# A change to a kernel

A Trainium2 kernel in Tile. Each change is traced through the code before it is run; then its result is given, and at the end why.

## The inputs

From the reference program:

~~~python
D_MODEL = 1024
BATCH = 1
SEQ = 256
DEPTH = 2
N_MIXERS = 2
A_CONFIGS = ((128, 1), (512, 4), (2048, 16))
A_GROUPS = len(A_CONFIGS)
A_HEADS = 16
A_HEAD_DIM = D_MODEL // A_HEADS
A_WIDTH = A_HEADS * A_HEAD_DIM
N_BUCKETS = 32
MAX_DISTANCE = 2048
B_HEADS = 4
B_DK = D_MODEL // 2 // B_HEADS
B_DV = D_MODEL // B_HEADS
B_QK = B_HEADS * B_DK
B_V = B_HEADS * B_DV
B_GATE_RANK = 16
B_TAU = 16.0
B_CHUNK = 64
B_IN = 2 * B_QK + B_V + B_GATE_RANK + B_V
D_FF = 2816
CONV_W = 3
EPS = 1e-6
NEG_INF = -1e30
N_A = (DEPTH + 1) // 2
N_B = DEPTH // 2
kernel_name = "hybrid_dilated_gla_convffn"
_drawn_inputs = setup_inputs
def setup_inputs(seed: int = 0) -> dict:
    key = jax.random.key(seed)
    ks = jax.random.split(key, 24)
    f32 = jnp.float32
    nrm = lambda k, shape, s: jax.random.normal(k, shape, f32) * s
    D = D_MODEL
    return {
        "x": nrm(ks[0], (BATCH, SEQ, D), 1.0),
        "c": nrm(ks[1], (BATCH, D), 1.0),
        "w_in_a": nrm(ks[2], (N_A, D, A_GROUPS * 3 * A_WIDTH), D ** -0.5),
        "w_out_a": nrm(ks[3], (N_A, A_WIDTH, D), A_WIDTH ** -0.5),
        "rel_bias": nrm(ks[4], (N_BUCKETS, A_GROUPS * A_HEADS), 0.5),
        "w_in_b": nrm(ks[5], (N_B, D, B_IN), D ** -0.5),
        "w_gate_b": nrm(ks[6], (N_B, B_GATE_RANK, B_QK), B_GATE_RANK ** -0.5),
        "b_gate_b": nrm(ks[7], (N_B, B_QK), 0.1),
        "gnorm_b": 1.0 + nrm(ks[8], (N_B, B_DV), 0.02),
        "w_out_b": nrm(ks[9], (N_B, B_V, D), B_V ** -0.5),
        "norm_mix": 1.0 + nrm(ks[10], (DEPTH, D), 0.02),
        "norm_ffn": 1.0 + nrm(ks[11], (DEPTH, D), 0.02),
        "w_ada": nrm(ks[12], (DEPTH, D, 6 * D), 0.5 * D ** -0.5),
        "b_ada": nrm(ks[13], (DEPTH, 6 * D), 0.02),
        "w_up": nrm(ks[14], (DEPTH, D, 2 * D_FF), D ** -0.5),
        "conv_w": nrm(ks[15], (DEPTH, CONV_W, 2 * D_FF), CONV_W ** -0.5),
        "conv_b": nrm(ks[16], (DEPTH, 2 * D_FF), 0.02),
        "w_down": nrm(ks[17], (DEPTH, D_FF, D), D_FF ** -0.5),
        "norm_final": 1.0 + nrm(ks[18], (D,), 0.02),
    }
def setup_inputs(seed=0):
    import zlib
    import numpy as np
    out = dict(_drawn_inputs(seed))
    spreads = {}
    factors = {'b_gate_b': 6.001,
     'gnorm_b': 8.0,
     'norm_mix': 6.756,
     'norm_ffn': 6.659,
     'conv_b': 6.834,
     'norm_final': 2.894}
    for name, (base, spread) in spreads.items():
        noise = np.random.default_rng([zlib.crc32(name.encode()), seed]).standard_normal(out[name].shape)
        drawn = base * np.exp(spread * noise) if base else spread * noise
        out[name] = __import__('jax').numpy.asarray(drawn.astype(out[name].dtype))
    for name, factor in factors.items():
        out[name] = (out[name] * factor).astype(out[name].dtype)
    return out
~~~

## The kernel

This version passes the check below. Parts that the changes do not touch are left out, as marked.

~~~python
import math
from contextlib import ExitStack, contextmanager
import numpy as np
import concourse.bass as bass
import concourse.tile as tile
from concourse import mybir
from concourse.masks import make_identity
from concourse._compat import with_exitstack
F32 = mybir.dt.float32
EXP_LN = "natural_log_exp_and_others"
F32R = mybir.dt.float32r
U32 = mybir.dt.uint32
AF = mybir.ActivationFunctionType
ALU = mybir.AluOpType
P = 128
D = 1024
T = 256
KT = D // P
E = 64
NPAIR = 8
NG = 3
FF = 2816
NFF = FF // P
NH_B = 4
CH = 64
EPS = 1e-6
NEG = -1e30
CONFIGS = ((128, 1), (512, 4), (2048, 16))
N_BUCKETS = 32
MAX_DISTANCE = 2048
ROWS = ((0, 512), (2, 128), (1, 128))
NROW = 768
KEYS = T + 2 * CH
C_BADA = 0
C_NMIX = C_BADA + 96
C_NFFN = C_NMIX + 16
C_NFIN = C_NFFN + 16
C_BG = C_NFIN + 8
C_GN = C_BG + 4
C_CW = C_GN + 2
C_CB = C_CW + 2 * 3 * 44
C_END = C_CB + 2 * 44
ADA_ORDER = [x for kt in range(KT) for x in ((0, kt), (1, kt))]
# ... lines 44 to 47 left out
def trunk(ctx: ExitStack, tc: tile.TileContext, I, out):
    nc = tc.nc
    PSUM = bass.MemoryType.PSUM
    const = ctx.enter_context(tc.tile_pool(name="const", bufs=1))
    state = ctx.enter_context(tc.tile_pool(name="state", bufs=1))
    wraw = ctx.enter_context(tc.tile_pool(name="wraw", bufs=4))
    wspl = ctx.enter_context(tc.tile_pool(name="wspl", bufs=3))
    tmp = ctx.enter_context(tc.tile_pool(name="tmp", bufs=3))
    psum = ctx.enter_context(tc.tile_pool(name="psum", bufs=2, space=PSUM))
    dram = ctx.enter_context(tc.tile_pool(name="dram", bufs=1, space=bass.MemoryType.DRAM))
    cycle = iter("pstspsts" * 1000)
    def bank(name="ps", tag=None):
        tag = tag or next(cycle)
        return psum.tile([P, 512], F32, tag=tag, name=name, bufs={"p": 2, "s": 4, "t": 2}[tag])
    mm = nc.tensor.matmul
    def exp_ln_after(last):
        with tc.issue_after(last.ins):
            nc.scalar.preload_act_table_set(EXP_LN)
    c_row = wspl.tile([P, 2048], F32, tag="whi", name="c_row")
    nc.scalar.dma_start(c_row[:1, :D], I["c"])
    x_all = state.tile([P, KT, T], F32, name="x_all")
    x = [x_all[:, kt, :] for kt in range(KT)]
    for i in range(2):
        nc.sync.dma_start(x_all[:, 4 * i : 4 * i + 4, :], I["xR"][:, 4 * i : 4 * i + 4, :])
    small = const.tile([P, C_END], F32, name="small")
    nc.scalar.dma_start(small[:, :C_CW], I["small"][:, :C_CW])
    tab = const.tile([33, 48], F32, name="tab")
    nc.scalar.dma_start(tab[:32, :], I["rel_bias"])
    nc.vector.memset(tab[32:33, :], 1.0)
    oh = wspl.tile([P, 2048], F32, tag="whi", name="oh")
    nc.scalar.dma_start(oh[:33, :NROW], I["onehot"])
    def col(at):
        return small[:, at : at + 1]
    ones_d = const.tile([P, P], F32, name="ones_d")
    nc.vector.memset(ones_d, 1.0 / D)
    eps = const.tile([P, 1], F32, name="eps")
    nc.vector.memset(eps, EPS)
    ident = const.tile([P, P], F32, name="ident")
    make_identity(nc, ident)
    one_b = const.tile([P, 32], F32, name="one_b")
    def scale_terms(sub):
        at = C_BADA + 24 * sub + 8
        b = small[:, at : at + 96].rearrange("p (l k) -> p l k", l=2)[:, :, 0:KT]
        g = small[:, (C_NMIX, C_NFFN)[sub] :][:, 0:16].rearrange("p (l k) -> p l k", l=2)
        return nc.vector.scalar_tensor_tensor(one_b[:, 16 * sub : 16 * sub + 16].rearrange("p (l k) -> p l k", l=2), b, 1.0, g,
                                              op0=ALU.add, op1=ALU.mult)
    c_bc = const.tile([P, D], F32, name="c_bc")
    for n in range(2):
        ps = bank("cb", "t")
        last_c = mm(ps, ones_d[:1, :], c_row[:1, 512 * n : 512 * n + 512], start=True, stop=True)
        silu = nc.scalar.activation(c_bc[:, 512 * n : 512 * n + 512], ps, AF.Silu, scale=float(D))
    mod = {}
    def ada_chunk(l, n, dmas=1):
        raw = wraw.tile([P, 2048], F32, tag="raw", name="ada_raw")
        for i in range(dmas):
            c = slice(2048 * i // dmas, 2048 * (i + 1) // dmas)
            nc.sync.dma_start(raw[:, c], I["w_ada"][l, n][:, c])
        for s in range(2):
            piece, kt = ADA_ORDER[2 * n + s]
            dot = tmp.tile([P, 1], F32, tag="dot", name="dot", bufs=4)
            w = raw[:, D * s : D * s + D]
            nc.vector.tensor_tensor_reduce(
                w, w, c_bc, op0=ALU.mult, op1=ALU.add, scale=1.0, scalar=0.0, accum_out=dot,
            )
            m = state.tile([P, 1], F32, tag=f"mod{l}{piece}{kt}", name="mod")
            b = col(C_BADA + 48 * l + 8 * piece + kt)
            if piece in (1, 4):
                g = col((C_NMIX if piece == 1 else C_NFFN) + 8 * l + kt)
                b1 = (16 if piece == 4 else 0) + 8 * l + kt
                last = nc.scalar.activation(m, dot, AF.Identity, scale=g, bias=one_b[:, b1 : b1 + 1])
            else:
                last = nc.scalar.activation(m, dot, AF.Identity, bias=b)
            mod[l, piece, kt] = m
        return last
    last_load, copied, last_lo = [None], [None], [None]
    def split(src, n, dmas=1, after=((), ()), late=(), low=()):
        raw = wraw.tile([P, 2048], F32, tag="raw", name="raw")
        for i in range(dmas):
            c = slice(n * i // dmas, n * (i + 1) // dmas)
            last_load[0] = nc.sync.dma_start(raw[:, c], src[:, c])
        hi = wspl.tile([P, 2048], F32R, tag="whi", name="whi")
        lo = wspl.tile([P, 2048], F32R, tag="wlo", name="wlo")
        for i in range(0, n, n // 2):
            c = slice(i, i + n // 2)
            with behind(*after[i > 0]):
                copied[0] = nc.scalar.copy(hi[:, c], raw[:, c])
        for i in range(0, n, n // 2):
            c = slice(i, i + n // 2)
            with behind(*(late if i else low)):
                last_lo[0] = nc.vector.tensor_tensor(lo[:, c], raw[:, c], hi[:, c].bitcast(F32), op=ALU.subtract)
        return hi, lo
    def mm3(ps, a, b, start, stop):
        mm(ps, a[0], b[0], start=start, stop=False)
        mm(ps, a[0], b[1], start=False, stop=False)
        return mm(ps, a[1], b[0], start=False, stop=stop)
    def hpart(name, dt, n=KT):
        return [state.tile([P, T], dt, tag=f"{name}{k}", name=name) for k in range(n)]
    norm_ops = []
    def rstd_of(squares, n=D, tag=None):
        ps = bank("ms", tag)
        for i, sq in enumerate(squares):
            a = mm(ps[:, :T], ones_d, sq, start=(i == 0), stop=(i == len(squares) - 1))
        ln = tmp.tile([P, T], F32, tag="ln", name="ln", bufs=2)
        nc.scalar.activation(ln, ps[:, :T], AF.Ln, bias=eps[:, 0:1], scale=D / n)
        r = tmp.tile([P, T], F32, tag="rstd", name="rstd", bufs=2)
        norm_ops[:] = a, nc.scalar.activation(r, ln, AF.Exp, scale=-0.5)
        return r
    sums = {}
    def add_square(kt):
        sq = tmp.tile([P, T], F32, tag="sq", name="sq")
        i = nc.scalar.activation(sq, x[kt], AF.Square)
        def add(part, other):
            acc = tmp.tile([P, T], F32, tag="sqacc", name="sqacc")
            last_sum[:] = [(nc.gpsimd if kt < 3 else nc.vector).tensor_tensor(acc, sums[part], other, op=ALU.add)]
            sums[part] = acc
        part = 2 if kt < 3 else kt // 7
        if kt in (0, 3, 7):
            sums[part] = sq
        else:
            add(part, sq)
        if kt == 5:
            add(0, sums[2])
            sixth[1:] = last_sum
        if kt < 6:
            squared[0] = i
    def shift(pool, columns):
        pad = pool.tile([P, columns], F32, tag=f"pad{len(pads)}", name="pad")
        pads.append(pad)
# ... lines 176 to 179 left out
    def by_residue(ap):
        return ap.rearrange("p (i r) -> p r i", r=4)
    def in_order(ap):
        return ap.rearrange("p (r i) -> p i r", r=4)
    def grouped(ap):
        return ap.rearrange("p (r i) -> p r i", r=4)
    def as_tokens(ap):
        return ap.rearrange("p (i r) -> p i r", r=4)
# ... lines 188 to 190 left out
    def behind(*those):
        with ExitStack() as st:
            for i in those:
                st.enter_context(tc.issue_after(i.ins))
            yield
    def normed(l, sub, r, kt):
        xr = tmp.tile([P, T], F32, tag="xr", name="xr")
        a, sh = mod[l, 3 * sub + 1, kt], mod[l, 3 * sub, kt]
        nc.vector.scalar_tensor_tensor(xr, x[kt], a[:, 0:1], r, op0=ALU.mult, op1=ALU.mult)
        hi, lo = h_hi[kt][:, :], h_lo[kt][:, :]
        i = nc.scalar.activation(hi, xr, AF.Identity, bias=sh[:, 0:1])
        j = nc.vector.scalar_tensor_tensor(
            lo, xr, sh[:, 0:1], hi.bitcast(F32), op0=ALU.add, op1=ALU.subtract
        )
        chain[kt] = chain[7] = i, j
        return h_hi[kt], h_lo[kt]
    def keep_warm(n):
        ps = bank("warm")
        for i in range(n):
            mm(ps[:, :P], ones_d, ones_d, start=True, stop=True)
    early_x = [state.tile([P, T + 16], F32, tag=f"ex{k}", name="early_x") for k in range(KT)]
    last_x, last_sum = [None, None], []
    def shift_columns(l, sub):
        with behind(*chain[7]):
            for kt in range(KT):
                nc.scalar.copy(early_x[kt][:, T : T + 1], mod[l, 3 * sub, kt])
    sixth = [None]
    def scale(l, sub, kt):
        i = nc.scalar.mul(early_x[kt][:, 0:T], x[kt], mod[l, 3 * sub + 1, kt][:, 0:1])
        if kt == 5:
            sixth[:1] = [i]
    def load_early(src):
        early = wraw.tile([P, 2048], F32, tag="raw", name="raw")
        nc.sync.dma_start(early[:, 0 : KT * P], src[:, 0 : KT * P])
        return early
    def all_normed(l, sub, tag, early):
        ps = bank("early", tag)
        def products(tiles):
            for kt in tiles:
                mm(ps[:, 0 : T + 1], early[:, P * kt : P * kt + P], early_x[kt][:, 0 : T + 1],
                   start=(kt == 0), stop=(kt == KT - 1))
        products(range(2))
        r = rstd_of([sums[0], sums[1]], tag="p")
        with behind(norm_ops[0]):
            products(range(2, KT))
        def whole(out):
            dot = tmp.tile([P, 1], F32, tag="dot", name="dot", bufs=4)
            nc.scalar.copy(dot, ps[:, T : T + 1])
            nc.vector.tensor_tensor(out, ps[:, 0:T], r, op=ALU.mult)
            nc.scalar.activation(out, out, AF.Identity, bias=dot[:, 0:1])
            return out
        return [normed(l, sub, r, kt) for kt in range(KT)], whole
    def residual(l, sub, kt, ps):
        g = mod[l, 3 * sub + 2, kt]
        with behind(*(last_sum if kt == 7 else ())):
            i = last_x[kt // 7] = nc.vector.scalar_tensor_tensor(x[kt], ps, g[:, 0:1], x[kt], op0=ALU.mult, op1=ALU.add)
        if kt < 6:
            squared[1] = i
    def parts(w, at, n=P):
        return w[0][:, at : at + n], w[1][:, at : at + n]
    rows_d = dram.tile([16, NROW], F32, name="rows_d")
    at_pool = tc.tile_pool(name="att", bufs=2)
    att = at_pool.__enter__()
    shift(att, 24)
    rows = att.tile([16, NROW], F32, tag="pt", name="rows")
    def load_bias(u):
        r, both = rows_d[:, :], []
        for hh in range(2):
            b = att.tile([P, KEYS + 2], F32, tag=f"bias{hh}", name="bias")
            at = r.offset + (2 * u + hh) * NROW
            for odd in range(2):
                own = slice(CH * odd, CH * odd + CH)
                nc.sync.dma_start(b[own, 2 * CH :], bass.AP(r.tensor, at + odd, [[4, CH], [1, T + 2]]))
                nc.sync.dma_start(b[own, 0 : 2 * CH].rearrange("p (g x) -> p g x", g=2),
                                  bass.AP(r.tensor, at + 512, [[1, CH], [P, 2], [1, CH]]))
            both.append(b[:, :])
        return both
    sq = wspl.tile([P, 2048], F32, tag="wlo", name="sq").rearrange("p (k t) -> p k t", k=KT)
    with behind(last_c):
        keep_warm(4)
    nc.vector.tensor_tensor(sq[:, 0:4, :], x_all[:, 0:4, :], x_all[:, 0:4, :], op=ALU.mult)
    with behind(silu):
        for i in (4, 6):
            last_sq = nc.scalar.activation(sq[:, i : i + 2, :], x_all[:, i : i + 2, :], AF.Square)
    for n in (0, 4):
        for m in (2, 1):
            last_add = nc.vector.tensor_tensor(sq[:, n : n + m, :], sq[:, n : n + m, :], sq[:, n + m : n + 2 * m, :], op=ALU.add)
        if n == 0:
            with behind(last_add):
                last_add = scale_terms(0)
    exp_ln_after(last_sq)
    r = rstd_of([sq[:, 0, :], sq[:, 4, :]])
    rows_ps, at = [], 0
    with behind(norm_ops[0]):
        keep_warm(3)
        for i, (g, n) in enumerate(ROWS):
            c = slice(at, at + n)
            ps = bank("rows", "tts"[i])[:16, 0:n]
            rows_ps.append((ps, c))
            mm(ps, tab[:, 16 * g : 16 * g + 16], oh[:33, c], start=True, stop=True)
            at += n
    first = norm_ops[1], last_add
    w0, h = [], []
    for kt in range(KT):
        with behind(*first):
            term = ada_chunk(0, kt, dmas=1 if kt else 2)
        h.append(normed(0, 0, r, kt))
        if kt:
            w0.append(split(I["w0"][kt], 15 * P))
        else:
            with behind(chain[0][1]):
                w0.append(split(I["w0"][kt], 15 * P, 2, after=((term,), (chain[0][0],))))
            with behind(copied[0]):
                for ps, c in rows_ps:
                    nc.scalar.copy(rows[:, c], ps)
            first = (last_lo[0],)
        if kt == 1:
            scale_terms(1)
    with tc.issue_after(last_load[0].ins):
        nc.sync.dma_start(rows_d, rows)
# ... lines 311 to 313 left out
    def next_ada():
        if rest:
            ada_chunk(*rest.pop(0))
    heads = [slice(E * hh, E * hh + E) for hh in range(2)]
    def scores(q, k):
        s = [bank("s", "s") for _ in range(4)]
        for h in range(2):
            n = T + 2 * h
            for i, (a, b) in enumerate(((0, 0), (1, 0), (0, 1))):
                for hh, e in enumerate(heads):
                    last = mm(s[2 * h + hh][:, 0:n], q[0][a][e, P * h : P * h + P], k[0][b][e, 0:n], start=(i == 0), stop=(i == 2))
        own_keys = [(h, g, hh, odd) for h in range(2) for g in (1, 2) for hh, odd in ((0, 0), (1, 1), (0, 1), (1, 0))]
        with behind(last):
            for h, g, hh, odd in own_keys:
                at = T + 2 * h + CH * (g - 1)
                e, to = heads[hh], slice(CH * odd, CH * odd + CH)
                own = slice(P * h + CH * odd, P * h + CH * odd + CH)
                last = mm(s[2 * h + hh][to, at : at + CH], q[g][e, own], k[g][e, own], start=True, stop=True)
        return s, last
    def probabilities(s, bias):
        m = tmp.tile([P, 16], F32, tag="m", name="m")
        normed_p = []
        prob = [att.tile([P, KEYS + 2], F32, tag="prob", name="prob", bufs=6) for _ in range(4)]
        for i in range(4):
            h, b = i // 2, bias[i % 2]
            n = KEYS + 2 * h
            back = bass.AP(b.tensor, b.offset + n - 1, [b.ap[0], [-1, n]])
            nc.vector.tensor_tensor_reduce(
                prob[i][:, 0:n], s[i][:, 0:n], back,
                op0=ALU.add, op1=ALU.max, scale=1.0, scalar=-3e38, accum_out=m[:, i : i + 1],
            )
        for h in range(2):
            rs, n = slice(2 * h, 2 * h + 2), KEYS + 2 * h
            nc.vector.tensor_scalar(m[:, 4:8][:, rs], m[:, 0:4][:, rs], -1.0, None, op0=ALU.mult)
            for i in (2 * h, 2 * h + 1):
                c = prob[i][:, 0:n]
                nc.scalar.activation(c, c, AF.Exp, bias=m[:, 4 + i : 5 + i], accum_out=m[:, 8 + i : 9 + i])
            nc.vector.reciprocal(m[:, 12:16][:, rs], m[:, 8:12][:, rs])
            for i in (2 * h, 2 * h + 1):
                f = m[:, 12 + i : 13 + i]
                pn = att.tile([P, KEYS], F32, tag="pn", name="pn", bufs=4)
                nc.vector.tensor_scalar(grouped(pn[:, 0:T]), by_residue(prob[i][:, 0:T]), f, None, op0=ALU.mult)
                nc.vector.tensor_scalar(pn[:, T:KEYS], prob[i][:, T + 2 * h : n], f, None, op0=ALU.mult)
                normed_p.append(pn)
        return normed_p, att.tile([P, 4, KEYS], F32, tag="pt", name="pt")
    def turn(tiles, normed_p, pt):
        for i in tiles:
            t = bank("t", "t")
            for j in range(3):
                c = slice(P * j, P * j + P)
                last = nc.tensor.transpose(t[:, c], normed_p[i][:, c], ident)
            (nc.vector.tensor_copy if i % 2 else nc.scalar.copy)(pt[:, i, :], t[:, 0:KEYS])
        return last
    def outputs(u, v, pt):
        po = bank("po", "t")
        for n in range(2):
            for hh, e in ((1, heads[1]), (0, heads[0])):
                mm(po[e, :T].rearrange("p (a b) -> p a b", a=2), v[n][:, e], pt[:, hh::2, P * n : P * n + P], start=(n == 0), stop=False)
        for r in range(4):
            for hh, e in enumerate(heads):
                at = P * (r % 2) + P + E * hh
                last = mm(po[e, CH * r : CH * r + CH], v[r // 2][:, at : at + E],
                   pt[:, r // 2 * 2 + hh, T + CH * (r % 2) : T + CH * (r % 2) + CH], start=False, stop=(r == 3))
        hi = att.tile([P, T], F32R, tag=f"ohi{u}", name="ohi", bufs=1)
        lo = att.tile([P, T], F32R, tag=f"olo{u}", name="olo", bufs=1)
        src, hv, lv = in_order(po[:, :T]), as_tokens(hi), as_tokens(lo)
        nc.scalar.copy(hv, src)
        nc.vector.tensor_tensor(lv, src, hv.bitcast(F32), op=ALU.subtract)
        o_hi.append(hi)
        o_lo.append(lo)
        return last
    last_q = [None]
    def evacuate(q, k, g, pq, pk):
        if g:
            last_q[0] = nc.scalar.mul(q[g], pq, 0.125)
            return nc.vector.tensor_copy(k[g], pk)
        qh, ql = q[0]
        nc.scalar.mul(qh, pq, 0.125)
        nc.vector.scalar_tensor_tensor(ql, pq, 0.125, qh.bitcast(F32), op0=ALU.mult, op1=ALU.subtract)
        pk = in_order(pk)
        kh, kl = (as_tokens(z[:, 0:T]) for z in k[0])
        nc.scalar.copy(kh, pk)
        return nc.vector.tensor_tensor(kl, pk, kh.bitcast(F32), op=ALU.subtract)
    def by_group(v, pv):
        copy = nc.scalar.copy
        top, low = slice(0, CH), slice(CH, P)
        copy(v[top, 0 : 2 * P], pv[top, 0 : 2 * P])
        copy(v[low, :].rearrange("p (g x) -> p g x", g=3)[:, ::2, :], pv[low, 0 : 3 * P].rearrange("p (g x) -> p g x", g=3)[:, ::2, :])
        copy(v[low, P : 2 * P], pv[top, 2 * P : 3 * P])
        copy(v[top, 2 * P : 3 * P], pv[low, P : 2 * P])
    def new_qk():
        q = [[att.tile([P, T], F32R, tag=f"q0{i}", name="q") for i in range(2)]]
        k = [[att.tile([P, T + 2], F32R, tag=f"k0{i}", name="k") for i in range(2)]]
        for z in k[0]:
            nc.gpsimd.memset(z[:, T:].bitcast(F32), 0.0)
        for g in (1, 2):
            q.append(att.tile([P, T], F32, tag=f"q{g}", name="q"))
            k.append(att.tile([P, T], F32, tag=f"k{g}", name="k"))
        return q, k
    def values(u, half, pv):
        with behind(*chain[7]):
            w = split(I["wv"][u - 1, half], 1536)
        for k4 in range(4):
            kt = 4 * half + k4
            wv = parts(w, 384 * k4, 384)
            for t in range(2):
                ht = [y[:, P * t : P * t + P] for y in h[kt]]
                end = mm3(pv[t][:, :384], ht, wv, kt == 0, kt == KT - 1)
        return end
    def queries(u, g, q, k, tag="p", after=()):
        w = split(I["wqk"][u - 2, g], 2048, after=(after, after))
        pqk = bank("pqk", tag)
        pq, pk = pqk[:, :T], pqk[:, T:]
        for kt in range(KT):
            s, e = kt == 0, kt == KT - 1
            mm3(pq, parts(w, 2 * P * kt), h[kt], s, False)
            end = mm3(pk, parts(w, 2 * P * kt + P), h[kt], False, e)
            if kt == 3:
                middle = end
        with behind(evacuate(q, k, g, pq, pk)):
            next_ada()
        return middle, end
    def by_groups(pv):
        v = [att.tile([P, NG * P], F32, tag=f"v{t}", name="v") for t in range(2)]
        for n in range(2):
            by_group(v[n], pv[n])
        return v
    def bias_of(u):
        with tc.issue_after(last_load[0].ins):
            return load_bias(u)
    b0 = [bank("pqk", tg) for tg in "ssspp"]
    pqk0 = [b[:, T * i : T * i + T] for b in b0[:3] for i in range(2)]
    pv = b0[3:]
    b1 = [bank("pqk", tg) for tg in "stt"]
    pqk1 = [b[:, T * i : T * i + T] for b in b1 for i in range(2)]
    for kt in range(KT):
        s, e = kt == 0, kt == KT - 1
        for i in range(2 * NG):
            mm3(pqk0[i], parts(w0[kt], P * i), h[kt], s and i % 2 == 0, e and i % 2 == 1)
        wv = parts(w0[kt], 6 * P, NG * P)
        for t in range(2):
            ht = [y[:, P * t : P * t + P] for y in h[kt]]
            mm3(pv[t][:, : NG * P], ht, wv, s, e)
        for i in range(2 * NG):
            mm3(pqk1[i], parts(w0[kt], 9 * P + P * i), h[kt], s and i % 2 == 0, e and i % 2 == 1)
    qk0, qk1 = new_qk(), new_qk()
    v = by_groups(pv)
    for qk, pqk, g in ((qk0, pqk0, 0), (qk1, pqk1, 0), (qk0, pqk0, 1), (qk0, pqk0, 2), (qk1, pqk1, 1), (qk1, pqk1, 2)):
        evacuate(*qk, g, pqk[2 * g], pqk[2 * g + 1])
    pv = [bank("pv", "p") for _ in range(2)]
    end = values(1, 0, pv)
    bias = bias_of(0)
    with behind(end):
        s, last = scores(*qk0)
    with behind(last):
        values(1, 1, pv)
    v0, v = v, by_groups(pv)
    before = probabilities(s, bias)
    qk = new_qk()
    with behind(last):
        end = queries(2, 0, *qk, tag="t", after=last_q)
    bias = bias_of(1)
    with behind(end[1]):
        turn((0, 1), *before)
        s, last = scores(*qk1)
    with behind(last):
        turn((2, 3), *before)
        outputs(0, v0, before[1])
    before = probabilities(s, bias)
    for u in range(2, NPAIR):
        if u > 2:
            bias = bias_of(u)
            qk = new_qk()
            with behind(last):
                queries(u, 0, *qk)
        middle, end = queries(u, 1, *qk)
        if u == 2:
            bias = bias_of(u)
            with tc.issue_after(last_load[0].ins):
                nc.sync.dma_start(x_all, I["xT"])
        with behind(middle):
            turn((0, 1), *before)
        with behind(end):
            turned = turn((2, 3), *before)
        queries(u, 2, *qk)
        pv = [bank("pv", "p") for _ in range(2)]
        end = values(u, 0, pv)
        if u < NPAIR - 1:
            end = values(u, 1, pv)
        with behind(end, turned):
            s, last = scores(*qk)
        with behind(last):
            last = outputs(u - 1, v, before[1])
        if u == NPAIR - 1:
            with behind(last):
                values(u, 1, pv)
        v = by_groups(pv)
        before = probabilities(s, bias)
    def between(n, kt):
        if (n, kt) == (0, 3):
            turn((0, 1), *before)
        elif (n, kt) == (0, 6):
            turn((2, 3), *before)
        elif (n, kt) == (1, 3):
            outputs(NPAIR - 1, v, before[1])
    def project(src, o_of, l, sub, between=None):
        ends = []
        shift_columns(l, 1)
        def tile_of(n):
            ps = [bank("py", ("sppt" if between else "ppst")[n])] * 2
            if n == 3:
                ps[1] = bank("py", "s")
            return split(src[n], 2048), ps
        def products(n, w, ps, order):
            for kt, i in order:
                with behind(*(ends[n - 2 :][:1] if (n, kt) == (2, 2) else ())):
                    e = mm3(ps[i][:, T * i : T * i + T], parts(w, 2 * P * kt + P * i), o_of(kt),
                            kt == 0 and (n == 3 or i == 0), kt == KT - 1 and (n == 3 or i == 1))
                if between and i == 1 and n < 2:
                    with behind(e):
                        between(n, kt)
            return e
        def leave(n, ps):
            for i in range(2):
                residual(l, sub, 2 * n + i, ps[i][:, T * i : T * i + T])
                add_square(2 * n + i)
                scale(l, 1, 2 * n + i)
        order = [(kt, i) for kt in range(KT) for i in range(2)]
        first = []
        if between:
            first = [tile_of(n) for n in range(2)]
            for n in range(2):
                products(n, *first[n], order[:-2])
        for n in range(4):
            w, ps = first[n] if n < len(first) else tile_of(n)
            if n == 3:
                order.sort(key=lambda x: x[1])
            ends.append(products(n, w, ps, order[-2:] if n < len(first) else order))
            if n == 3:
                early = load_early(I["w_up"][l, 0])
# ... lines 554 to 560 left out
    def ffn(l, early):
# ... lines 562 to 565 left out
        with tc.tile_pool(name=f"ffn{l}", bufs=2) as pool:
            shift(pool, 16)
            g_hi = [pool.tile([P, T], F32R, tag=f"ghi{i}", name="ghi", bufs=1) for i in range(NFF)]
            g_lo = [pool.tile([P, T], F32R, tag=f"glo{i}", name="glo", bufs=1) for i in range(NFF)]
            shift(pool, 8)
            level = {kt: [pool.tile([P, T], F32R, tag=f"lv{kt}{s}", name="lv", bufs=1) for s in range(2)] for kt in (6, 7)}
            for i in range(NFF):
# ... lines 573 to 577 left out
                if i == 0:
# ... lines 579 to 584 left out
                    with behind(*chain[5]):
                        pu = [whole(pool.tile([P, T], F32, tag="u", name="u")), pab[:, :T]]
# ... lines 587 to 598 left out
                for s in range(2):
                    f = i + NFF * s
                    cw = [col(C_CW + 132 * l + 44 * j + f) for j in range(3)]
                    r = pool.tile([P, T], F32, tag=f"r{s}", name="r")
# ... lines 603 to 609 left out
                sa = pool.tile([P, T], F32, tag="sa", name="sa")
                silu = nc.scalar.activation(sa, ab[0], AF.Silu)
                g32 = pool.tile([P, T], F32, tag="g32", name="g32")
# ... lines 613 to 643 left out
    gl_pool = tc.tile_pool(name="gla", bufs=1)
    gla = gl_pool.__enter__()
    def gt(shape, name, dt=F32, bufs=1, tag=None):
        return gla.tile(shape, dt, tag=tag or name, name=name, bufs=bufs)
# ... lines 648 to 652 left out
    PARTS = ((0, 1), (1, NH_B - 1))
# ... lines 654 to 665 left out
    def log_gates():
        with behind(*chain[5]):
            w_gl = split(I["w_glr"], 7 * 16 + P)
        ps = bank("glr", "t")
        for kt in range(KT):
            mm3(ps[:, :T], parts(w_gl, 16 * kt), h[kt], kt == 0, kt == KT - 1)
        glr = gt([16, T], "glr")
        glr_copy.append(nc.vector.tensor_copy(glr, ps[:16, :T]))
        shift(gla, 8)
        return [gates_of(*part, glr) for part in PARTS]
    def gates_of(first, n, glr):
        def new(name, tag, columns=n * T):
            return gt([P, columns], name, tag=f"{tag}{min(first, 1)}")
# ... lines 679 to 687 left out
        nc.scalar.activation(ea, ea, AF.Exp, scale=-1.0)
        nc.scalar.activation(ea, ea, AF.Ln, bias=1.0)
# ... lines 690 to 694 left out
        last = cs3[:, :, CH - 1 : CH]
# ... lines 696 to 699 left out
        nc.scalar.activation(e_d, dl, AF.Exp, scale=1.0 / 16)
        nc.scalar.activation(e_q, cs, AF.Exp, scale=-1.0 / 16)
        nc.scalar.activation(e_k, cs, AF.Exp, scale=1.0 / 16)
# ... lines 703 to 705 left out
    pv = [[bank("pv", tg) for _ in range(2)] for tg in "ps"]
# ... lines 707 to 742 left out
        part = min(hd, 1)
# ... lines 744 to 750 left out
        ps = bank("kdt", "t")
# ... lines 752 to 781 left out
    def output(hd, *state):
        normed_output(hd, products(hd, *state))
# ... lines 784 to 796 left out
    def normed_output(hd, po, after=()):
        sq = gt([P, 2 * T], "osq", bufs=1)
        nc.scalar.activation(sq, po, AF.Square)
        acc = gt([P, T], "oacc", bufs=1)
        nc.vector.tensor_tensor(acc, sq[:, 0:T], sq[:, T : 2 * T], op=ALU.add)
        with behind(*after):
            rr = rstd_of([acc], 256, "s")
        on = gt([P, 2, T], f"on{hd}")
        for et in range(2):
            nc.vector.scalar_tensor_tensor(on[:, et, :], po[:, T * et : T * et + T], col(C_GN + et), rr,
                                           op0=ALU.mult, op1=ALU.mult)
        o_n.append(on)
    r_g = []
    def level_tiles():
        tiles = []
        for tag in ("A0", "B0", "C0", "cs0"):
            tiles.append(gt([P, T], "lv", F32R, tag=tag))
            with behind(turned_keys[0]):
                nc.scalar.copy(tiles[-1], h[len(tiles) // 3][1 - len(tiles) % 2])
        return tiles[0:2], tiles[2:4]
# ... lines 817 to 820 left out
        for kt in range(KT):
# ... lines 822 to 868 left out
    ps = bank("ms")
    nc.vector.tensor_scalar(x[7], x[7], col(C_NFIN + 7), None, op0=ALU.mult)
    def turned(tiles):
        for kt in tiles:
            for t, own in enumerate(halves):
                i = nc.tensor.transpose(y_ps[t][kt // 4][:, P * (kt % 4) : P * (kt % 4) + P], x[kt][:, own], ident)
        return i
    def mean_square(parts):
        for part in parts:
            for t, own in enumerate(halves):
                i = mm(ps[:, 2 * t : 2 * t + 2], sums[part][:, own], ones_d[:, 0:2], start=(part == t == 0), stop=(part == t == 1))
        return i
    with behind(last_pd[0]):
        last = mean_square([0])
    with behind(last):
        last = turned(range(2))
    with behind(last):
        last = mean_square([1])
    with behind(last):
        turned(range(2, KT))
    ln = tmp.tile([P, 4], F32, tag="m", name="ln")
    nc.scalar.activation(ln, ps[:, 0:4], AF.Ln, bias=eps[:, 0:1])
    r = tmp.tile([P, 4], F32, tag="m", name="rstd")
    nc.scalar.activation(r, ln, AF.Exp, scale=-0.5)
    y = wspl.tile([P, 2048], F32, tag="whi", name="y")
    for half in range(2):
        for t, own in enumerate(halves):
            c = slice(512 * half, 512 * half + 512)
            d = y[:, D * t : D * t + D][:, c]
            if t:
                nc.vector.tensor_scalar(d, y_ps[t][half], r[:, 2:3], None, op0=ALU.mult)
            else:
                nc.scalar.mul(d, y_ps[t][half], r[:, 0:1])
            (nc.sync if t or not half else nc.scalar).dma_start(out[own, c], d)
def _bias_onehot():
    oh = np.zeros((33, NROW), np.float32)
    exact = N_BUCKETS // 2
    at = 0
    for g, size in ROWS:
        window, dilation = CONFIGS[g]
        dist = np.arange(512) - 255 if g == 0 else 4 * (np.arange(P) - 63)
        n = np.maximum(dist, exact).astype(np.float32)
        large = exact + (
            np.log(n / np.float32(exact)) / np.float32(math.log(MAX_DISTANCE / exact)) * np.float32(N_BUCKETS - exact)
        ).astype(np.int32)
        bucket = np.where(dist < exact, dist, np.minimum(large, N_BUCKETS - 1))
        ok = (dist >= 0) & (dist <= window) & (dist % dilation == 0) & (dist < T)
        for j in range(size):
            oh[bucket[j] if ok[j] else 32, at + j] = 1.0 if ok[j] else NEG
        at += size
    return oh
def _laid_out(a):
    A = {}
    def vec(v):
        return v.reshape(-1, P).T
    A["c"] = a["c"]
    A["small"] = np.concatenate(
        [vec(a[n]) for n in ("b_ada", "norm_mix", "norm_ffn", "norm_final", "b_gate_b", "gnorm_b", "conv_w", "conv_b")],
        axis=1,
    )
    xT = a["x"][0].T.reshape(KT, P, T).transpose(1, 0, 2)
    A["xT"], A["xR"] = xT, xT.reshape(P, KT, T // 4, 4).swapaxes(2, 3).reshape(P, KT, T)
    wa = a["w_ada"].reshape(2, D, 6, KT, P)
    wa = np.stack([wa[:, :, p, k, :] for p, k in ADA_ORDER], axis=1)
    A["w_ada"] = wa.reshape(2, 24, 2, D, P).transpose(0, 1, 4, 2, 3).reshape(2, 24, P, 2 * D)
    A["rel_bias"] = a["rel_bias"]
    A["onehot"] = _bias_onehot()
    w = a["w_in_a"][0].reshape(KT, P, NG, 3, NPAIR, P)
    qk = w[:, :, :, 0:2]
    A["w0"] = np.concatenate(
        [
            qk[:, :, :, :, 0].reshape(KT, P, 6 * P),
            w[:, :, :, 2, 0].reshape(KT, P, 3 * P),
            qk[:, :, :, :, 1].reshape(KT, P, 6 * P),
        ],
        axis=2,
    )
    A["wqk"] = qk[:, :, :, :, 2:].transpose(4, 2, 1, 0, 3, 5).reshape(6, NG, P, 2048)
    A["wv"] = w[:, :, :, 2, 1:].reshape(2, 4, P, NG, 7, P).transpose(4, 0, 2, 1, 3, 5).reshape(7, 2, P, 1536)
    def pairs(w):
        n = w.shape[1] // 256
        return w.reshape(KT, P, n, 256).transpose(2, 1, 0, 3).reshape(n, P, 2048)
    A["w_out_a"] = pairs(a["w_out_a"][0])
    A["w_out_b"] = pairs(a["w_out_b"][0])
    wu = a["w_up"].reshape(2, KT, P, 2, NFF, P)
    A["w_up"] = wu.transpose(0, 4, 2, 1, 3, 5).reshape(2, NFF, P, 2048).copy()
    A["w_up"][:, 0] = wu[..., 0, :].transpose(0, 2, 3, 1, 4).reshape(2, P, 2048)
    wd = a["w_down"].reshape(2, 2, 11, P, KT, P)
    A["w_down"] = wd.transpose(0, 4, 1, 3, 2, 5).reshape(2, KT, 2, P, 11 * P)
    wb = a["w_in_b"][0]
    wqk = wb[:, 0:1024].reshape(KT, P, 2, NH_B, P)
    A["w_qk_b"] = wqk.transpose(3, 1, 0, 2, 4).reshape(NH_B, P, 2048).copy()
    A["w_qk_b"][0] = wqk[:, :, :, 0].transpose(1, 2, 0, 3).reshape(P, 2048)
    A["w_v_b"] = wb[:, 1024:2048].reshape(4, 2, P, D).transpose(0, 2, 1, 3).reshape(4, P, 2 * D)
    A["w_glr"] = wb[:, 2048:2064].reshape(KT, P, 16).transpose(1, 0, 2).reshape(P, KT * 16)
    A["w_glr"] = np.pad(A["w_glr"], ((0, 0), (0, P - 16)))
    A["w_r_b"] = pairs(wb[:, 2064:])
    A["w_gate"] = a["w_gate_b"][0]
    s, t = np.arange(P)[:, None], np.arange(P)[None, :]
    A["causal"] = np.stack([(s // CH == t // CH) & (s <= t)] * 2, axis=1).astype(np.float32)
    return {k: np.ascontiguousarray(v) for k, v in A.items()}
def build(arrays):
    import concourse.bacc as bacc
    nc = bacc.Bacc("TRN2", target_bir_lowering=False, num_devices=1, dynamic_dma_scratch_size=4096)
    I = {
        k: nc.dram_tensor(f"in_{k}", v.shape, mybir.dt.from_np(v.dtype), kind="ExternalInput").ap()
        for k, v in arrays.items()
    }
    out = nc.dram_tensor("out_y", (T, D), F32, kind="ExternalOutput").ap()
    with tile.TileContext(nc, schedule_with_timeline_sim=True) as tc:
        trunk(tc, I, out)
    return nc
def kernel(**inputs):
    from concourse.bass_utils import run_bass_kernel_spmd
    arrays = _laid_out({k: np.asarray(v) for k, v in inputs.items()})
    nc = build(arrays)
    r = run_bass_kernel_spmd(nc, [{f"in_{k}": v for k, v in arrays.items()}], core_ids=[0])
    y = r.results[0]["out_y"]
    return np.ascontiguousarray(y.reshape(1, T, D))
~~~

## The check

Each version is built for the chip and then run in the instruction-level simulator with its race detector on. The run must end, and the outputs must be finite and agree with the reference within bounds. A version can fail by a data race, a semaphore race, a deadlock, NaN or inf, wrong values, a read of memory that it has not written, or a refusal by the build. The simulator fills memory that was never written with NaN and refuses most reads of bytes that still belong to an earlier tile. Tile gives a tile its slot at its first write; tiles of one tag take their slots in the order in which the code first writes them, while other ready work may be reordered; a deadlock over slots is found when the kernel is built.

## Change 1, to the kernel above

~~~diff
--- before.py
+++ after.py
@@ -65,6 +65,8 @@
             nc.scalar.preload_act_table_set(EXP_LN)
     c_row = wspl.tile([P, 2048], F32, tag="whi", name="c_row")
     nc.scalar.dma_start(c_row[:1, :D], I["c"])
+    c_col = const.tile([P, 2 * KT], F32, name="c_col")
+    nc.scalar.dma_start(c_col, I["c_col"])
     x_all = state.tile([P, KT, T], F32, name="x_all")
     x = [x_all[:, kt, :] for kt in range(KT)]
     for i in range(2):
@@ -91,24 +93,39 @@
         g = small[:, (C_NMIX, C_NFFN)[sub] :][:, 0:16].rearrange("p (l k) -> p l k", l=2)
         return nc.vector.scalar_tensor_tensor(one_b[:, 16 * sub : 16 * sub + 16].rearrange("p (l k) -> p l k", l=2), b, 1.0, g,
                                               op0=ALU.add, op1=ALU.mult)
+    def keep_warm(n):
+        ps = bank("warm")
+        for i in range(n):
+            mm(ps[:, :P], ones_d, ones_d, start=True, stop=True)
+    keep_warm(4)
     c_bc = const.tile([P, D], F32, name="c_bc")
     for n in range(2):
         ps = bank("cb", "t")
         last_c = mm(ps, ones_d[:1, :], c_row[:1, 512 * n : 512 * n + 512], start=True, stop=True)
         silu = nc.scalar.activation(c_bc[:, 512 * n : 512 * n + 512], ps, AF.Silu, scale=float(D))
+    silu_c = const.tile([P, 2 * KT], F32, name="silu_c")
+    silu = nc.scalar.activation(silu_c, c_col, AF.Silu)
     mod = {}
     def ada_chunk(l, n, dmas=1):
         raw = wraw.tile([P, 2048], F32, tag="raw", name="ada_raw")
         for i in range(dmas):
             c = slice(2048 * i // dmas, 2048 * (i + 1) // dmas)
             nc.sync.dma_start(raw[:, c], I["w_ada"][l, n][:, c])
+        if (l, n) == (0, 0):
+            ps = bank("mod", "t")
+            for i in range(2 * KT):
+                mm(ps[:, 2 * (i % 2) : 2 * (i % 2) + 2], raw[:, P * i : P * i + P], silu_c[:, i // 2 * 2 : i // 2 * 2 + 2],
+                   start=(i == 0), stop=(i == 2 * KT - 1))
         for s in range(2):
             piece, kt = ADA_ORDER[2 * n + s]
-            dot = tmp.tile([P, 1], F32, tag="dot", name="dot", bufs=4)
-            w = raw[:, D * s : D * s + D]
-            nc.vector.tensor_tensor_reduce(
-                w, w, c_bc, op0=ALU.mult, op1=ALU.add, scale=1.0, scalar=0.0, accum_out=dot,
-            )
+            if (l, n) == (0, 0):
+                dot = ps[:, 2 * s : 2 * s + 1]
+            else:
+                dot = tmp.tile([P, 1], F32, tag="dot", name="dot", bufs=4)
+                w = raw[:, D * s : D * s + D]
+                nc.vector.tensor_tensor_reduce(
+                    w, w, c_bc, op0=ALU.mult, op1=ALU.add, scale=1.0, scalar=0.0, accum_out=dot,
+                )
             m = state.tile([P, 1], F32, tag=f"mod{l}{piece}{kt}", name="mod")
             b = col(C_BADA + 48 * l + 8 * piece + kt)
             if piece in (1, 4):
@@ -204,10 +221,6 @@
         )
         chain[kt] = chain[7] = i, j
         return h_hi[kt], h_lo[kt]
-    def keep_warm(n):
-        ps = bank("warm")
-        for i in range(n):
-            mm(ps[:, :P], ones_d, ones_d, start=True, stop=True)
     early_x = [state.tile([P, T + 16], F32, tag=f"ex{k}", name="early_x") for k in range(KT)]
     last_x, last_sum = [None, None], []
     def shift_columns(l, sub):
@@ -272,14 +285,12 @@
     with behind(silu):
         for i in (4, 6):
             last_sq = nc.scalar.activation(sq[:, i : i + 2, :], x_all[:, i : i + 2, :], AF.Square)
-    for n in (0, 4):
-        for m in (2, 1):
-            last_add = nc.vector.tensor_tensor(sq[:, n : n + m, :], sq[:, n : n + m, :], sq[:, n + m : n + 2 * m, :], op=ALU.add)
-        if n == 0:
-            with behind(last_add):
-                last_add = scale_terms(0)
+    for m in (2, 1):
+        last_add = nc.vector.tensor_tensor(sq[:, 0:m, :], sq[:, 0:m, :], sq[:, m : 2 * m, :], op=ALU.add)
+    with behind(last_add):
+        scale_terms(0)
     exp_ln_after(last_sq)
-    r = rstd_of([sq[:, 0, :], sq[:, 4, :]])
+    r = rstd_of([sq[:, i, :] for i in (0, 4, 5, 6, 7)])
     rows_ps, at = [], 0
     with behind(norm_ops[0]):
         keep_warm(3)
@@ -289,11 +300,11 @@
             rows_ps.append((ps, c))
             mm(ps, tab[:, 16 * g : 16 * g + 16], oh[:33, c], start=True, stop=True)
             at += n
-    first = norm_ops[1], last_add
+    first = norm_ops[1:]
     w0, h = [], []
     for kt in range(KT):
         with behind(*first):
-            term = ada_chunk(0, kt, dmas=1 if kt else 2)
+            term = ada_chunk(0, kt, dmas=2 if kt < 2 else 1)
         h.append(normed(0, 0, r, kt))
         if kt:
             w0.append(split(I["w0"][kt], 15 * P))
@@ -358,7 +369,7 @@
         return normed_p, att.tile([P, 4, KEYS], F32, tag="pt", name="pt")
     def turn(tiles, normed_p, pt):
         for i in tiles:
-            t = bank("t", "t")
+            t = bank("t", "ttss"[i])
             for j in range(3):
                 c = slice(P * j, P * j + P)
                 last = nc.tensor.transpose(t[:, c], normed_p[i][:, c], ident)
@@ -394,8 +405,7 @@
         kh, kl = (as_tokens(z[:, 0:T]) for z in k[0])
         nc.scalar.copy(kh, pk)
         return nc.vector.tensor_tensor(kl, pk, kh.bitcast(F32), op=ALU.subtract)
-    def by_group(v, pv):
-        copy = nc.scalar.copy
+    def by_group(v, pv, copy):
         top, low = slice(0, CH), slice(CH, P)
         copy(v[top, 0 : 2 * P], pv[top, 0 : 2 * P])
         copy(v[low, :].rearrange("p (g x) -> p g x", g=3)[:, ::2, :], pv[low, 0 : 3 * P].rearrange("p (g x) -> p g x", g=3)[:, ::2, :])
@@ -433,10 +443,10 @@
         with behind(evacuate(q, k, g, pq, pk)):
             next_ada()
         return middle, end
-    def by_groups(pv):
+    def by_groups(pv, other=nc.scalar.copy):
         v = [att.tile([P, NG * P], F32, tag=f"v{t}", name="v") for t in range(2)]
         for n in range(2):
-            by_group(v[n], pv[n])
+            by_group(v[n], pv[n], (nc.scalar.copy, other)[n])
         return v
     def bias_of(u):
         with tc.issue_after(last_load[0].ins):
@@ -447,17 +457,17 @@
     b1 = [bank("pqk", tg) for tg in "stt"]
     pqk1 = [b[:, T * i : T * i + T] for b in b1 for i in range(2)]
     for kt in range(KT):
-        s, e = kt == 0, kt == KT - 1
-        for i in range(2 * NG):
-            mm3(pqk0[i], parts(w0[kt], P * i), h[kt], s and i % 2 == 0, e and i % 2 == 1)
-        wv = parts(w0[kt], 6 * P, NG * P)
-        for t in range(2):
-            ht = [y[:, P * t : P * t + P] for y in h[kt]]
-            mm3(pv[t][:, : NG * P], ht, wv, s, e)
-        for i in range(2 * NG):
-            mm3(pqk1[i], parts(w0[kt], 9 * P + P * i), h[kt], s and i % 2 == 0, e and i % 2 == 1)
+        whi, wlo = w0[kt]
+        hhi, hlo = h[kt]
+        for part, (w, y) in enumerate(((whi, hhi), (whi, hlo), (wlo, hhi))):
+            s, e = part == kt == 0, part == 2 and kt == KT - 1
+            for t in range(2):
+                mm(pv[t][:, : NG * P], y[:, P * t : P * t + P], w[:, 6 * P : 9 * P], start=s, stop=e)
+            for at, ps in ((0, pqk0), (9 * P, pqk1)):
+                for i in range(2 * NG):
+                    mm(ps[i], w[:, at + P * i : at + P * i + P], y, start=s and i % 2 == 0, stop=e and i % 2 == 1)
     qk0, qk1 = new_qk(), new_qk()
-    v = by_groups(pv)
+    v = by_groups(pv, nc.vector.tensor_copy)
     for qk, pqk, g in ((qk0, pqk0, 0), (qk1, pqk1, 0), (qk0, pqk0, 1), (qk0, pqk0, 2), (qk1, pqk1, 1), (qk1, pqk1, 2)):
         evacuate(*qk, g, pqk[2 * g], pqk[2 * g + 1])
     pv = [bank("pv", "p") for _ in range(2)]
@@ -474,19 +484,16 @@
         end = queries(2, 0, *qk, tag="t", after=last_q)
     bias = bias_of(1)
     with behind(end[1]):
-        turn((0, 1), *before)
         s, last = scores(*qk1)
-    with behind(last):
-        turn((2, 3), *before)
-        outputs(0, v0, before[1])
-    before = probabilities(s, bias)
+    next_before = probabilities(s, bias)
     for u in range(2, NPAIR):
         if u > 2:
             bias = bias_of(u)
             qk = new_qk()
             with behind(last):
                 queries(u, 0, *qk)
-        middle, end = queries(u, 1, *qk)
+        with behind(last):
+            middle, end = queries(u, 1, *qk)
         if u == 2:
             bias = bias_of(u)
             with tc.issue_after(last_load[0].ins):
@@ -495,9 +502,17 @@
             turn((0, 1), *before)
         with behind(end):
             turned = turn((2, 3), *before)
-        queries(u, 2, *qk)
+        middle, end = queries(u, 2, *qk)
+        if u == 2:
+            with behind(end):
+                outputs(0, v0, before[1])
+                before = next_before
+                turn((0, 1), *before)
         pv = [bank("pv", "p") for _ in range(2)]
         end = values(u, 0, pv)
+        if u == 2:
+            with behind(end):
+                turned = turn((2, 3), *before)
         if u < NPAIR - 1:
             end = values(u, 1, pv)
         with behind(end, turned):
@@ -931,6 +946,8 @@
     wa = a["w_ada"].reshape(2, D, 6, KT, P)
     wa = np.stack([wa[:, :, p, k, :] for p, k in ADA_ORDER], axis=1)
     A["w_ada"] = wa.reshape(2, 24, 2, D, P).transpose(0, 1, 4, 2, 3).reshape(2, 24, P, 2 * D)
+    A["w_ada"][0, 0] = wa[0, :2].reshape(2, KT, P, P).transpose(2, 1, 0, 3).reshape(P, 2 * D)
+    A["c_col"] = np.repeat(vec(a["c"]), 2, axis=1)
     A["rel_bias"] = a["rel_bias"]
     A["onehot"] = _bias_onehot()
     w = a["w_in_a"][0].reshape(KT, P, NG, 3, NPAIR, P)
~~~

### Trace

1. Hunks in order.
- `c_col`: new const tile [128,16], loaded by DMA from a new input.
- `keep_warm` moved up; its 4-matmul call now precedes the `cb` matmuls.
- `silu_c`: new const tile [128,16]. `silu` is rebound to it.
- `ada_chunk(0,0)`: 16 matmuls into a new PSUM bank of tag "t"; `dot` becomes a PSUM column.
- Square sums: the upper half's adds go; `rstd_of` takes five squares.
- `first = norm_ops[1:]`; the DMA split changes for kt 1.
- `turn`: tags "ttss" instead of "t".
- `by_group(s)`: the copy engine becomes a parameter.
- First projection: matmuls reordered by part.
- Attention: turns and outputs of pair 0 move into trip u = 2; `next_before` is added.
- Host: `w_ada[0,0]` re-laid, `c_col` built.

2. Values of the new dot. Host `c_col` is `vec(c)` repeated by 2, so columns 2k and 2k+1 both hold c[128k+p]. `wa[0,:2].reshape(2,KT,P,P).transpose(2,1,0,3)` gives [p, kt, s, column]. For i = 0 the code takes raw[:,0:128] (kt 0, s 0) with silu_c[:,0:2] into columns 0:2. For i = 7: kt 3, s 1, silu_c[:,6:8], columns 2:4. For i = 15: kt 7, s 1. The contraction runs over p and is summed over kt, which is the dot wanted. The reader takes column 2s. Numerically sound.

3. Accumulation. Only i = 0 has `start`; i = 1 writes columns 2:4 with their bits cleared by i = 0, since first_mm clears the whole bank in the quadrants written (the Trainium skill, PSUM page). It therefore overwrites, and i = 2 adds. Closed by `stop=(i == 2 * KT - 1)`.

4. Operands. F32 with F32, stationary [128,128], moving [128,2], output 8 bytes per partition. ScalarE may read PSUM, so `activation(m, dot, ...)` is legal. `c_col` is filled by its DMA before `silu_c` reads it, and `ones_d` is memset above the moved `keep_warm`. Nothing unwritten is read here.

5. Does the new bank of tag "t" find a slot? Tag "t" has `"t": 2`. The tiles of that tag, in the order the code first writes them:
- `cb` for n = 0, and `cb` for n = 1;
- the cyclic banks: `cycle` is "pstspsts", so `keep_warm(4)` gets p, `rstd_of` without a tag gets s, and `keep_warm(3)` gets t;
- the rows banks, `bank("rows", "tts"[i])`: i = 0 is t, i = 1 is t, i = 2 is s;
- then `ps = bank("mod", "t")` inside `ada_chunk(0, 0)`.

The sequence is cb, cb, warm, rows0, rows1, mod. The cb banks free after the two c_bc activations and warm after its matmuls, so rows0 and rows1 come to hold both slots. The first matmul of `mod` then needs rows0 or rows1 to be released.

6. Who releases the rows banks? A tile is released after all its accessors. Their only reader is
`with behind(copied[0]): for ps, c in rows_ps: nc.scalar.copy(rows[:, c], ps)`.
These are ScalarE copies, and `copied[0]` is a ScalarE copy too, so `issue_after` puts an edge on each rows copy towards `copied[0]`.

7. What does `copied[0]` wait for? At kt = 0 it is the last copy made in `split(I["w0"][kt], 15 * P, 2, after=((term,), (chain[0][0],)))`. The loop enters `with behind(*after[i > 0])`: the first half-copy goes behind `term`, the second behind `chain[0][0]`. The second is what `copied[0]` finally holds. `chain[0][0]` is the ScalarE activation `i` in `normed(0, 0, r, 0)`, which reads `xr` and the shift `sh = mod[0, 0, 0]`. `xr` itself is formed with `a = mod[0, 1, 0]`.

8. And `mod[0,0,0]`? `ADA_ORDER` begins (0,0),(1,0), so chunk n = 0 produces exactly mod[0,0,0] and mod[0,1,0]. In the new branch both are activations whose input is `dot = ps[:, 2 * s : 2 * s + 1]`, the `mod` bank. They cannot run before its 16 matmuls.

9. The ring closes: first `mod` matmul → release of a "t" slot → rows copy → `copied[0]` → `chain[0][0]` → mod[0,0,0] → `mod` matmuls. Could rows0 be freed some other way? No other instruction on it exists, and both rows copies lie in the same `behind(copied[0])` block. Could `mod` be written ahead of rows1? First writes of a tag follow code order, and the rows matmuls stand before the kt loop. Could the cb or warm banks supply a slot? They precede the rows tiles and their slots are what the rows tiles receive. Before the change the dot was an SBUF accumulator of a VectorE instruction, so the rows copies could wait behind it harmlessly; the new PSUM bank is what adds the missing edge.

10. Remaining places. `rstd_of([sq[:, i, :] for i in (0,4,5,6,7)])`: index 0 holds the sum of 0 to 3 after adds with m = 2, 1, and 4 to 7 hold plain squares; the total is right. `norm_ops[1:]` is one instruction in a list, so `behind(*first)` is fine.

11. First projection by part: kt 0, part 0 has `start` for each bank's first group; the second group in the bank starts nowhere and overwrites on cleared bits. The three products (hi·hi, hi·lo, lo·hi) match `mm3`. VectorE `tensor_copy` on the second V half, with PSUM input and fp32, is legal.

12. Attention slots. `next_before` writes four `pn` tiles with `bufs=4` while pair 0's four still await `turn((0, 1), *before)` and `turn((2, 3), *before)` in trip u = 2. Those turns are behind `middle` and `end` of `queries(2,1)`, which wait on scores of `qk1`, not on the new `pn`. `prob` with 6 slots: prob1[2] and [3] need pair 0's first two, free once pair 0's `pn` are written. The turns' "s" banks need pair 1's reduces, which have no need of `pn`. `pt` with 2 slots: rows, pair 0, pair 1, each freed in order. No second ring shows.

13. Weighing: one fault, certain on every schedule, is the wait over "t" slots among rows0, rows1 and `mod`. It precedes all attention work, and a slot cycle is found while the kernel is built. Values, operand rules and reads examined elsewhere are sound. The forecast is that the build will stop with a deadlock over the "t" PSUM slots.

Verdict before the run: it deadlocks (chance of passing: 4 in 100).

### Result

The version deadlocked.

~~~text
DeadlockException: Deadlock detected!
Tile k_916 (needed by I-918, InstMemset from kernel.py::418) is waiting for a slot of tag 'k00' of pool 'att' (bufs=2); all of that tag's slots are held by k_722, k_732.
Tile k_917 (needed by I-919, InstMemset from kernel.py::418) is waiting for a slot of tag 'k01' of pool 'att' (bufs=2); all of that tag's slots are held by k_723, k_733.
Tile ada_raw_242 (needed by I-243, InstDMACopy from kernel.py::113) is waiting for a slot of tag 'raw' of pool 'wraw' (bufs=4); all of that tag's slots are held by ada_raw_178, ada_raw_218, raw_206, raw_233.
Tile mod_181 (needed by I-182, InstMatmult from kernel.py::117) is waiting for a slot of tag 't' of pool 'psum' (bufs=2); all of that tag's slots are held by rows_172, rows_174.
If the tiles on a line above must be live at the same time, raise bufs= for their tag or give some of them another tag.
  line 1001, in kernel: nc = build(arrays)
  line 995, in build: with tile.TileContext(nc, schedule_with_timeline_sim=True) as tc:
~~~

## Trying a fix

Steps 5 to 9 found this fault. The message confirms it: `mod_181`, needed by matmul I-182, waits for one of the 2 "t" slots, held by `rows_172` and `rows_174`. The bank needs a tag without those holders; "p" offers one.

~~~diff
--- before.py
+++ after.py
@@ -113,5 +113,5 @@
             nc.sync.dma_start(raw[:, c], I["w_ada"][l, n][:, c])
         if (l, n) == (0, 0):
-            ps = bank("mod", "t")
+            ps = bank("mod", "p")
             for i in range(2 * KT):
                 mm(ps[:, 2 * (i % 2) : 2 * (i % 2) + 2], raw[:, P * i : P * i + P], silu_c[:, i // 2 * 2 : i // 2 * 2 + 2],
~~~

Tag "p" has 2 slots and only the four warm-up matmuls precede `mod` there, so `mod` starts freely and the rows copies follow. The two value banks then need the warm bank and `mod` released; both are, before the projection, which itself needs `mod[0, 0, 0]`. The waits for `k00`, `k01` and `raw` should be followers of the ring. The main risk is a second fault in the reordered attention, where no ring shows. Chance of passing: 80 in 100.

The patched version passed the check.

The run confirms that the `mod` bank's place in tag "t" was the fault and that the other waits in the message were followers. It does not test each hunk of the change alone, and the patched version was not run on a chip. The patch cures the fault with one tag and keeps the whole change. It gives up a free "p" slot: the second value bank now waits for `mod`. Tag "s" has room too.

## Why change 1 failed

The deciding rule is stated under The check: a tile needs a free slot at its first write, and tiles of one tag are first written in code order. In the earlier code `dot` was an SBUF tile, so no PSUM slot stood between the chunk and the rows copies, and holding those copies behind `copied[0]` cost no slot that the chunk needed.

On a chip. The build stops while the instructions are being ordered, so no program exists and nothing reaches a chip.

The trace in hindsight. Steps 5 to 9 decided it, and their ring holds.

Step 1's "its 4-matmul call now precedes the `cb` matmuls" is false: the diff adds a second `keep_warm(4)`, and the call under `with behind(last_c)` stays. Step 5's listing of the cyclic banks is therefore false too. The two `keep_warm(4)` calls take p and s, the untagged `rstd_of` takes t and `keep_warm(3)` takes s. The third tile of tag "t" is the `ms` bank of `rstd_of`, not warm, and step 9's "warm" should be read the same way. The ring is unaffected, since that bank also comes ahead of the rows banks and does not wait for them.

Step 12's "No second ring shows" is borne out: the patched version keeps the change's attention order as written, and it built and passed.

Step 11's "the second group in the bank starts nowhere and overwrites on cleared bits" holds.

To carry over. When a change gives a value a new tile of a pool, list the tiles of its tag in first-write order and follow each holder's accesses back through every data dependence, slot wait and `behind` edge, checking whether they depend on that new value.
